# A change to a kernel

A Trainium2 kernel in raw Bass. Each change is traced through the code before it is run; then its result is given, and at the end why.

## The inputs

From the reference program:

~~~python
D_MODEL = 1024
BATCH = 1
SEQ = 512
DEPTH = 1
D_CONV = D_MODEL
CONV_WIDTH = 3
N_HEADS = 16
HEAD_DIM = 64
D_ATTN = N_HEADS * HEAD_DIM
ATTN_PATTERNS = ((128, 1), (512, 4), (2048, 16))
QB = 128
IN_COLS = 4 * D_CONV + 4 * D_ATTN + 2 * D_MODEL
EPS = 1e-6
NEG_INF = -1e30
FORCE_SCORE = 1e9
ROPE_THETA = 500000.0
Q_BLOCK = 128
A_HEADS = 8
A_KV_HEADS = 2
A_HEAD_DIM = 64
A_ROPE_DIM = A_HEAD_DIM // 4
CMP_LEN = 32
CMP_STRIDE = 16
CMP_HIDDEN = 256
SLC_LEN = 64
SLC_TOPK = 16
WINDOW = 512
A_WIDTH = A_HEADS * A_HEAD_DIM
A_KV_WIDTH = A_KV_HEADS * A_HEAD_DIM
B_HEADS = 8
Q_LORA = 256
KV_LORA = 128
B_NOPE = 64
B_ROPE = 32
B_V = 64
B_QK = B_NOPE + B_ROPE
B_WIDTH = B_HEADS * B_V
MIX_WIDTH = A_WIDTH + B_WIDTH
IN_SIZES = (A_WIDTH, A_KV_WIDTH, A_KV_WIDTH, A_KV_WIDTH, A_KV_WIDTH, A_KV_WIDTH, A_KV_WIDTH,
            3 * A_HEADS, Q_LORA, KV_LORA, B_ROPE)
IN_WIDTH = sum(IN_SIZES)
P_HEADS = 8
N_KEYS = 128
N_EXPERTS = N_KEYS * N_KEYS
P_KEY_DIM = 256
P_TOPK = 16
def setup_inputs(seed=0):
    out = dict(first_inputs(seed))
    for name, value in second_inputs(seed + 1).items():
        if name != "x":
            out[name + "_2"] = value
    return out
def setup_inputs(seed=0):
    import zlib
    import numpy as np
    out = dict(_drawn_inputs(seed))
    spreads = {}
    factors = {'norm_g': 3.433,
     'b_merge': 8.0,
     'norm1_gain_2': 3.031,
     'nsa_q_gain_2': 8.0,
     'nsa_kc_gain_2': 8.0,
     'nsa_ks_gain_2': 8.0,
     'nsa_kw_gain_2': 8.0,
     'mla_q_lora_gain_2': 5.789,
     'mla_kv_lora_gain_2': 5.125,
     'mla_q_gain_2': 6.065,
     'mla_k_gain_2': 5.643,
     'out_gain_a_2': 5.417,
     'out_gain_b_2': 5.332,
     'norm2_gain_2': 8.0,
     'peer_w_q_2': 5.375,
     'peer_sub_keys_2': 5.353,
     'peer_u_2': 5.925,
     'peer_v_2': 5.339}
    for name, (base, spread) in spreads.items():
        noise = np.random.default_rng([zlib.crc32(name.encode()), seed]).standard_normal(out[name].shape)
        drawn = base * np.exp(spread * noise) if base else spread * noise
        out[name] = __import__('jax').numpy.asarray(drawn.astype(out[name].dtype))
    for name, factor in factors.items():
        out[name] = (out[name] * factor).astype(out[name].dtype)
    return out
~~~

## The kernel

This version passes the check below. Parts that the changes do not touch are left out, as marked.

~~~python
from contextlib import ExitStack
import concourse.bass as bass
import numpy as np
from concourse import mybir
F32 = mybir.dt.float32
F32R = mybir.dt.float32r
BF16 = mybir.dt.bfloat16
I32 = mybir.dt.int32
U32 = mybir.dt.uint32
ALU = mybir.AluOpType
ACT = mybir.ActivationFunctionType
AX = mybir.AxisListType.X
P = 128
T = 512
TT = T // P
D = 1024
KC = D // P
EPS = 1e-6
NEG = -1e30
LOWEST = -3e38
# ... lines 21 to 37 left out
ROWS = 8
# ... lines 39 to 50 left out
N_CMP = 31
CMP_LEN = 32
# ... lines 53 to 60 left out
SCALE_A = 64.0 ** -0.5
SCALE_B = 96.0 ** -0.5
CONST = {}
def _consts():
    parts, at = [], 0
    def put(name, a):
        nonlocal at
        a = np.asarray(a, np.float32)
        full = np.zeros((P, a.shape[1]), np.float32)
        full[: a.shape[0]] = a
        CONST[name] = (at, at + a.shape[1])
        at += a.shape[1]
        parts.append(full)
# ... lines 74 to 78 left out
    for base in (0, 64):
        for i in range(8):
# ... lines 81 to 91 stand in the diff
    inv_a = np.float32(500000.0) ** (-np.arange(0, 16, 2, dtype=np.float32) / np.float32(16))
    inv_b = np.float32(500000.0) ** (-np.arange(0, 32, 2, dtype=np.float32) / np.float32(32))
    for base in (0, 64):
        f_a[base:base + 8] = inv_a
# ... lines 96 to 101 stand in the diff
    put("eps", np.full((P, 1), EPS))
# ... lines 103 to 110 left out
def _alibi():
# ... lines 112 to 115 left out
    slopes = np.exp2(-8.0 * np.arange(1, 17) / 16)
# ... lines 117 to 124 stand in the diff
        self.n = i * per + m
        self.turn = i * (per // RING) + m // RING
        self.slot = m % RING
        self.parts = (m, i, per)
    def ahead(self, by=AHEAD):
        m, i, per = self.parts
        return Job(m + by, i, per)
def two_layer_kernel(nc, tiles, x_t, consts, gains, alibi, positions, cmp_w1, cmp_w2, w_uq, w_ukv,
                     sub_keys, peer_u, peer_v, gates_dram, acts_dram, out, out_rows):
    ctx = ExitStack()
    with ctx:
        def sem(name):
            return ctx.enter_context(nc.semaphore(name))
        KB = 1024
        base = nc.sbuf_base if isinstance(nc.sbuf_base, int) else 0
        base = (base + 255) // 256 * 256
        def at(name, place, shape, dt=F32):
            return nc.alloc_sbuf_tensor_at(name, shape, dt, offset=base + int(place))
# ... lines 143 to 162 left out
        ms = cols("ms", 64)
        rstd = cols("rstd", 64)
# ... lines 165 to 170 left out
        rq_a = cols("rq_a", 32)
        rq_b = cols("rq_b", 32)
# ... lines 173 to 180 left out
        prod = at("prod", place, [P, T + 2])
# ... lines 182 to 184 left out
        kc_sq = cprob[:, 0:N_CMP]
# ... lines 186 to 189 left out
        R = (place + 63) // 64 * 64
# ... lines 191 to 200 left out
        bias = at("bias", A0 + 26 * KB, [P, 2, T])
# ... lines 202 to 207 left out
        sq = at("sq", R, [P, KC, T])
# ... lines 209 to 215 stand in the diff
        w1s = at("w1s", R, [P, 2, CMP_LEN // 2, 256])
        cqr = at("cqr", R + 32 * KB, [P, 2, T])
        ckvr = at("ckvr", R + 36 * KB, [P, T])
        krg = at("krg", R + 38 * KB, [P, T])
        kvc = at("kvc", R + 52 * KB, [P, 2, 2, T])
        ksw = at("ksw", R + 44 * KB, [P, 2, T])
        vsw = at("vsw", R + 48 * KB, [P, 2, T])
        qh = at("qh", R + 52 * KB, [P, 4, T])
        sqq = at("sqq", R + 60 * KB, [P, 4, T])
        sqk = at("sqk", R + 68 * KB, [P, 2, T])
        sqc = at("sqc", R + 72 * KB, [P, 3, T])
        rope = at("rope", R + 78 * KB, [P, 4, T])
# ... lines 228 to 232 left out
        kp = at("kp", R + 90 * KB, [P, 2, CMP_LEN // 2, 2 * N_CMP])
        hid = at("hid", R + 72 * KB, [P, 4, 2 * N_CMP])
# ... lines 235 to 244 stand in the diff
                     for n, places in enumerate([(18, 23), (28, 60), (65, 70), (0, 5)])]
# ... lines 246 to 273 left out
        rows = at("rows", R + 32 * KB, [P, ROWS, KC, P])
# ... lines 275 to 281 left out
        bank = [ctx.enter_context(nc.psum_tensor(f"bank{i}", [P, T], F32)) for i in range(8)]
        def k(name, rows=slice(0, P), cols=None):
            a, b = CONST[name]
            return con[rows, a:b] if cols is None else con[rows, a + cols.start:a + cols.stop]
        def g(name, j=0, rows=slice(0, P)):
            a = GAIN[name] + j
            return gain[rows, a:a + 1]
        ident, ones = k("ident"), k("ones")
# ... lines 290 to 295 left out
        setup_done, halfb_made = sem("setup_done"), sem("halfb_made")
        sq_made, ssq_made, ms_made, rstd_made = (sem(s) for s in ("sq_made", "ssq_made", "ms_made", "rstd_made"))
        sums_made, roots_made, rrow_made = (sem(s) for s in ("sums_made", "roots_made", "rrow_made"))
        diag_made, row_made, normed, hi_act, lo_act = (sem(s) for s in ("diag_made", "row_made", "normed", "hi_act", "lo_act"))
# ... lines 300 to 312 left out
        def S(name):
            if name not in named:
                named[name] = sem(name)
            return named[name]
# ... lines 317 to 324 left out
        def multiply(pe, j, hi, lo, before=None, chunks=range(KC), first=0):
# ... lines 326 to 341 left out
        def was_taken(eng, j):
# ... lines 343 to 352 stand in the diff
            for b in range(2):
# ... lines 354 to 366 left out
            return 8 * (i % 3) + 2 * qt + e
# ... lines 368 to 373 stand in the diff
                if y["cmp"] is not None and before % 3 == 0:
# ... lines 375 to 385 left out
        def pair_turn(pe, i, e):
            pe.wait_ge(S("p_scaled"), 8 * i + 4 * e + 4)
            for step in range(3):
# ... lines 389 to 391 left out
                for qt, col in PAIR_STEPS[step]:
                    for kb in range(qt + 1):
                        last = turn(pe, bank[4 + t % 2][:, col + kb * P:col + (kb + 1) * P],
                                    pair_prob[i % 4][e][:, QOFF[qt] + kb * P:QOFF[qt] + (kb + 1) * P], ident)
# ... lines 396 to 401 stand in the diff
                last = turn(pe, bank[7][0:64, qt * P:(qt + 1) * P], cprob[:, 64 * qt:64 * qt + 64], ident)
# ... lines 403 to 467 left out
        def _(pool):
# ... lines 469 to 477 left out
            def power(n_ms, n):
                pool.wait_ge(ms_made, n_ms)
                pool.tensor_tensor(rstd[:, 0:n], ms[:, 0:n], neg_half[:, 0:n], ALU.pow).then_inc(rstd_made, 1)
# ... lines 481 to 492 left out
            pool.dma_start(pos_i[:, :], positions.broadcast_to((P, T))).then_inc(S("pos_w2_landed"), 16)
# ... lines 494 to 511 stand in the diff
                               gates_dram[:, :, grp * GJ:(grp + 1) * GJ, :].rearrange("b p j t -> p b (j t)"))\
# ... lines 513 to 563 left out
        def _(pe):
# ... lines 565 to 655 left out
            pe.wait_ge(S("d_finished"), 4)
            for tt in range(TT):
# ... lines 658 to 702 stand in the diff
            for kv in range(2):
# ... lines 704 to 711 stand in the diff
# ... lines 712 to 715 left out
            for grp in range(2):
                for part in range(2):
                    last = pe.matmul(bank[3][32 * grp:32 * grp + N_CMP, 64 + 64 * grp:128 + 64 * grp],
                                     hid[:, 2 + part, grp * N_CMP:(grp + 1) * N_CMP], w2s[:, 1, part, :],
# ... lines 720 to 738 stand in the diff
            last.then_inc(row_made, 1)
            pe.wait_ge(S("kc_step"), 6)
            pe.matmul(bank[3][:, 320:320 + N_CMP], k("rot64"), kcr[:, :], start=True, stop=True).then_inc(S("kc_step"), 1)
            pe.wait_ge(S("w_mla_landed"), 32)
            def product(p):
                b = bank[p % 2]
                if p >= 2:
# ... lines 746 to 794 stand in the diff
# ... lines 795 to 838 left out
            last.then_inc(ssq_made, 1)
            u_job(1)
            def routes(tt):
# ... lines 842 to 844 left out
# ... lines 845 to 851 stand in the diff
# ... lines 852 to 927 left out
        def _(act):
# ... lines 929 to 997 left out
            with act.Fori(0, 4) as i:
                def J(m):
                    return Job(J_B + m, i, 8)
                for h in range(2):
# ... lines 1002 to 1012 left out
                    act.activation(mg_hi[:, bass.ds(i * 2 + h, 1), :], m1[:, :], ACT.Copy,
                                   scale=0.5).then_inc(mghi_made, 1)
# ... lines 1015 to 1023 left out
# ... lines 1024 to 1032 stand in the diff
                act.activation(dst, src, ACT.Square).then_inc(sm, 1)
            def rotary_tables():
                for j in range(2):
                    act.wait_ge(S("angles"), j + 1)
                    act.activation(rope[:, 2 * j + 1, :], angle[:, j, :], ACT.Sin).then_inc(S("rope_made"), 1)
                    act.activation(angle_abs[:, j, :], angle[:, j, :], ACT.Abs).then_inc(S("rope_made"), 1)
                for j in range(2):
                    act.wait_ge(S("rope_made"), 2 * j + 2)
                    act.activation(rope[:, 2 * j, :], angle_abs[:, j, :], ACT.Sin, scale=-1.0,
                                   bias=k("half_pi")).then_inc(S("rope_made"), 1)
            for m in range(14):
# ... lines 1044 to 1056 left out
                elif m == 3:
                    act.activation(krg[0:32, :], krg[0:32, :], ACT.Tanh, scale=0.5).then_inc(done, 1)
# ... lines 1059 to 1064 left out
            for b in range(2):
                act.wait_ge(S("vb_turned"), b + 1)
# ... lines 1067 to 1076 stand in the diff
                copy(hid[:, 2 * kv:2 * kv + 2, :],
# ... lines 1078 to 1080 left out
            square(kc_sq[:, :], bank[3][:, 0:N_CMP], S("kc_step"))
# ... lines 1082 to 1105 stand in the diff
                    act.wait_ge(S("p_negmax"), i + 1)
                for qt in range(TT):
                    s = slice(QOFF[qt], QOFF[qt] + QW[qt])
                    n = pair_col(i, e, qt)
                    act.activation(pair_prob[i % 4][e][:, s], pair_prob[i % 4][e][:, s], ACT.Exp,
                                   bias=negmax[:, n:n + 1], accum_out=den[:, n:n + 1]).then_inc(S("p_exp"), 1)
# ... lines 1112 to 1182 left out
            def scale_routes(tt):
# ... lines 1184 to 1186 left out
                for h in range(8):
                    act.activation(ssb[:, 2 * h:2 * h + 2, :],
                                   bank[4 + h // 2][:, (h % 2) * 256:(h % 2) * 256 + 256].rearrange("p (a n) -> p a n", a=2),
                                   ACT.Copy, scale=rstd[:, tt * 8 + h:tt * 8 + h + 1]).then_inc(S("routes_scaled"), 1)
            def copy_selection(tt):
# ... lines 1192 to 1194 left out
                else:
                    to = slice((tt - 1) * P, tt * P)
# ... lines 1197 to 1203 stand in the diff
            for slot in range(RING):
                act.sem_inc(acts_stored[slot], 16)
            act.wait_ge(S("x_step"), 1)
            for h in range(2):
                copy(xtok[:, 4 * h:4 * h + 4, :], bank[4 + h][:, :].rearrange("p (k d) -> p k d", k=4), S("x_step"))
# ... lines 1209 to 1215 stand in the diff
            for tt in range(TT):
# ... lines 1217 to 1304 left out
        def _(dve):
# ... lines 1306 to 1463 left out
                dve.tensor_tensor(res[:, kc, :], hg[:, kc, :], rrow[:, 0, :], ALU.mult).then_inc(S("h1_made"), 1)
# ... lines 1465 to 1504 left out
            for m in range(1, 14):
# ... lines 1506 to 1512 left out
                if m == 7:
                    dve.wait_ge(S("rope_made"), 6)
                    dve.wait_ge(S("shifted"), 32)
                    for kv in range(2):
                        for grp in range(2):
# ... lines 1518 to 1521 left out
                            pos = gain[:, at0:at0 + CMP_LEN // 2].unsqueeze(2).broadcast_to((P, CMP_LEN // 2, N_CMP))
# ... lines 1523 to 1526 left out
# ... lines 1527 to 1569 stand in the diff
                    dve.wait_ge(S("roped"), r_ - 1)
                tmp = rtmp[rows, r_ % 2, :]
                dve.tensor_tensor(tmp, bank[4 + r_ % 2][rows, :], rope[rows, 2 * table + 1, :], ALU.mult)\
                    .then_inc(S("rot_used"), 1)
# ... lines 1574 to 1599 stand in the diff
            apply_rope(5, ksw[:, 1, :])
# ... lines 1601 to 1606 left out
# ... lines 1607 to 1627 stand in the diff
# ... lines 1628 to 1669 left out
            def cmp_scale(c):
                step = S("c_step")
                dve.wait_ge(S("c_soft"), 4 * c + 4)
                dve.tensor_reduce(by_head(den), cmp_real, AX, ALU.add).then_inc(step, 1)
# ... lines 1674 to 1682 left out
            dve.wait_ge(S("rq_made"), 1)
# ... lines 1684 to 1701 stand in the diff
            def pair_scale(i):
# ... lines 1703 to 1718 left out
                if x["cmp"] is not None:
# ... lines 1720 to 1727 stand in the diff
# ... lines 1728 to 1758 left out
            dve.wait_ge(ssq_made, 3)
            dve.tensor_scalar(ms[:, 0:32], bank[7][:, 0:32], 1.0 / 256, EPS, ALU.mult, ALU.add).then_inc(ms_made, 1)
# ... lines 1761 to 1766 left out
            def mark(ins):
                q[0] += 1
# ... lines 1769 to 1775 stand in the diff
# ... lines 1776 to 1805 left out
                dve.tensor_copy(i16f[:, :, :], i16[:, :, :]).then_inc(S("i16_made"), 1)
# ... lines 1807 to 1836 left out
# ... lines 1837 to 1843 stand in the diff
# ... lines 1844 to 1938 left out
def lay_out(i):
    f = {k: np.asarray(v) for k, v in i.items()}
    w_in = _weights(f["w_in"][0])
    part = {n: w_in[8 * j:8 * j + 8] for j, n in enumerate("xc bg cg zc q k v za gc ga".split())}
# ... lines 1943 to 1947 left out
    q, kc, vc, ks, vs, kw, vw, gt, cq, ckv, kr = (w2[:, cut[j]:cut[j + 1]] for j in range(11))
    order = [h for c in range(4) for h in (c, c + 4)]
    qh = q.reshape(D, 8, 64)[:, order].reshape(D, 512)
# ... lines 1951 to 1956 stand in the diff
# ... lines 1957 to 1963 left out
    def put(name, v):
        gains[:v.shape[0], GAIN[name]:GAIN[name] + v.shape[1]] = v
# ... lines 1966 to 1970 left out
    for n, s in (("q", "nsa_q_gain_2"), ("kc", "nsa_kc_gain_2"), ("ks", "nsa_ks_gain_2"), ("kw", "nsa_kw_gain_2")):
# ... lines 1972 to 1979 stand in the diff
    pos = f["cmp_pos_2"][0].T
# ... lines 1981 to 1987 left out
    ukv = f["mla_w_ukv_2"][0].reshape(P, 8, 2, 64).transpose(0, 2, 1, 3)
    return dict(
# ... lines 1990 to 1996 stand in the diff
# ... lines 1997 to 2011 left out
~~~

## The check

Each version is built for the chip and then run in the instruction-level simulator with its race detector on. The run must end, and the outputs must be finite and agree with the reference within bounds. A version can fail by a data race, a semaphore race, a deadlock, NaN or inf, wrong values, a read of memory that it has not written, or a refusal by the build. The simulator fills memory that was never written with NaN and refuses most reads of bytes that still belong to an earlier tile.

## Change 1, to the kernel above

~~~diff
--- before.py
+++ after.py
@@ -81,11 +81,6 @@
             r[base + i, base + i + 8] = -1
             r[base + i + 8, base + i] = 1
     put("rot64", r.T)
-    r = np.zeros((P, 32))
-    for i in range(16):
-        r[64 + i + 16, i] = -1
-        r[64 + i, i + 16] = 1
-    put("rot32", r)
     put("iota", np.tile(np.arange(P), (P, 1)))
     f_a = np.zeros(P, np.float32)
     f_b = np.zeros(P, np.float32)
@@ -96,6 +91,8 @@
         f_a[base + 8:base + 16] = inv_a
     f_b[64:80] = inv_b
     f_b[80:96] = inv_b
+    f_b[96:112] = -inv_b
+    f_b[112:128] = inv_b
     put("freq", np.stack([f_a, f_b], 1))
     put("valid", (p[:, None] >= CMP_LEN - 1))
     put("half_pi", np.full((P, 1), np.pi / 2))
@@ -117,8 +114,8 @@
     b = -slopes[:, None, None] * delta[None] + np.log(np.maximum(n, 1))[None]
     return (np.where(n[None] > 0, b, NEG) / SCALE_A).astype(np.float32)
 GAIN = dict(norm_g=0, final_g=8, b_merge=16, conv_w=32, norm1=56, q=64, kc=65, ks=66, kw=67,
-            cq=68, ckv=70, mq=71, mk=72, out=73, norm2=81, pos=89)
-N_GAIN = 121
+            cq=68, ckv=70, mq=71, mk=72, out=73, norm2=81, pos=89, nope=121, width=122, half_width=123)
+N_GAIN = 124
 class Job:
     def __init__(self, m, i=0, per=RING):
         assert per % RING == 0
@@ -209,7 +206,11 @@
         sq2 = at("sq2", R + 16 * KB, [P, KC, T])
         hg = at("hg", R + 32 * KB, [P, KC, T])
         xn = at("xn", R + 52 * KB, [P, 2, T])
-        diag = at("diag", R + 86 * KB, [P, 8, P])
+        diag = at("diag", R + 86 * KB, [P, 2, P])
+        pick = at("pick", R + 87 * KB, [P, 160])
+        head_y = [at(f"head_y{n}", R + a * KB, [P, T]) for n, a in enumerate((40, 42))]
+        head_m = [at(f"head_m{n}", R + a * KB, [P, T]) for n, a in enumerate((28, 86))]
+        head_t = at("head_t", R + 88 * KB, [P, T])
         mean = at("mean", R + 48 * KB, [P, T])
         mend = at("mend", R + 50 * KB, [P, T])
         rrow = at("rrow", R + 86 * KB, [P, 2, T])
@@ -235,10 +236,10 @@
         hid_rows = at("hid_rows", R + 74 * KB, [P, 2, 256])
         vtb = at("vtb", R + 97.75 * KB, [P, 2, TT, P])
         rtmp = at("rtmp", R + 68 * KB, [P, 2, T])
-        wuq = at("wuq", R, [P, 2, 8 * 96])
-        wukv = at("wukv", R + 6 * KB, [P, 2, 8, 64])
+        wuq = at("wuq", R, [P, 2, 8, P])
+        wukv = at("wukv", R + 90 * KB, [P, 2, 8, 64])
         mv = at("mv", R + 10 * KB, [P, TT, T])
-        sqb = at("sqb", R + 18 * KB, [P, 2, T])
+        sqb = at("sqb", R + 18 * KB, [P, 5, T])
         mq = at("mq", 64 * KB, [P, 8, T])
         mk = at("mk", 80 * KB, [P, 8, T])
         pair_prob = [[at(f"pair_prob{n}_{e}", R + a * KB, [P, QALL]) for e, a in enumerate(places)]
@@ -343,10 +344,14 @@
             eng.wait_ge(taken[j.slot], j.turn + 2)
         def turn(pe, out, x, unit):
             return pe.transpose(out, x, unit)
-        def of_tiles(n):
-            return lambda t: t[:, 0:64].rearrange("p (t n) -> p t n", t=TT)[:, :, 0:n]
-        SMALL = [of_tiles(14), lambda t: t[0:N_CMP, 0:2], of_tiles(16)]
-        SMALL_MS = [3, 4, 6]
+        def window(kind, r, rows=slice(0, P)):
+            a = {"halves": 32, "one": 95, "two": 130}[kind] - r
+            return pick[rows, a:a + 32]
+        def of_heads(t):
+            return t[:, :].rearrange("p (t j r) -> p t j r", t=TT, j=4)[:, :, :, 0:2]
+        def K_ROW(h):
+            return 32 * (h // 2) + 2 + h % 2
+        hid_at = [slice(0, 2 * N_CMP), slice(64, 64 + 2 * N_CMP)]
         half = [slice(0, 64), slice(64, P)]
         PAIRS = []
         for c in range(4):
@@ -368,6 +373,9 @@
         def pair_scores(pe, i, step):
             x = PAIRS[i]
             before = 3 * i + step - 2
+            if i >= 8 and step == 0:
+                pe.wait_ge(S("roped"), 15)
+                pe.wait_ge(S("mk_normed"), 2 * (i - 8) + 2)
             if before >= 0:
                 pe.wait_ge(S("p_masked"), 8 * (before // 3) + MASKED[before % 3])
                 y = PAIRS[before // 3]
@@ -396,6 +404,7 @@
                 last.then_inc(S("p_turned"), 1)
         def cmp_turn(pe, c):
             pe.wait_ge(S("c_scaled"), c + 1)
+            pe.wait_ge(S("mk_normed"), 2 * c + 2)
             if c:
                 pe.wait_ge(S("c_copied"), c)
             for qt in range(TT):
@@ -494,18 +503,24 @@
             pool.dma_start(w2s[:, :, :, :], cmp_w2).then_inc(S("pos_w2_landed"), 16)
             pool.wait_ge(job_done, J_D + 1 + RING)
             pool.dma_start(w1s[:, :, :, :], cmp_w1).then_inc(S("w1_landed"), 16)
+            pool.wait_ge(S("h1_made"), 1 + KC)
+            pool.memset(pick[:, :], 0.0).then_inc(setup_done, 1)
+            for n, (rows_, cols_) in enumerate([(slice(0, 64), slice(32, 33)), (slice(64, P), slice(33, 34)),
+                                                (slice(0, P), slice(95, 96)), (slice(0, P), slice(130, 132))]):
+                pool.wait_ge(setup_done, 3 + n)
+                pool.memset(pick[rows_, cols_], 1.0).then_inc(setup_done, 1)
             for grp in range(2):
                 was_taken(pool, Job(J_D + 4 + grp))
             pool.dma_start(kvc[64:128, 0, :, 0:T - 1], kvc[0:64, 0, :, 1:T]).then_inc(S("shifted"), 16)
             pool.dma_start(kvc[0:64, 1, :, 0:T - 1], kvc[64:128, 1, :, 1:T]).then_inc(S("shifted"), 16)
             pool.wait_ge(S("hidden_made"), 2)
-            pool.dma_start(wuq[:, :, :], w_uq).then_inc(S("w_mla_landed"), 16)
+            pool.dma_start(wuq[:, :, :, :], w_uq).then_inc(S("w_mla_landed"), 16)
             pool.dma_start(wukv[:, :, :, :], w_ukv).then_inc(S("w_mla_landed"), 16)
             for c in range(1, 6):
                 add_up(sq, 3 * KC + c + 1, c)
             pool.wait_ge(job_done, J_F + 1 + RING)
             pool.dma_start(subk[:, :, :], sub_keys).then_inc(S("subk_landed"), 16)
-            power(7, 32)
+            power(1, 32)
             def load_gates(grp):
                 slot = grp % 2
                 pool.dma_start(wg[:, slot, :, :, :].rearrange("p b j t -> p b (j t)"),
@@ -658,45 +673,46 @@
                 last = turn(pe, bank[6][:, tt * 24:(tt + 1) * 24], krg[0:24, tt * P:(tt + 1) * P],
                                     k("ident", slice(0, 24), slice(0, 24)))
             last.then_inc(S("gates_turned"), 1)
-            pe.wait_ge(S("d_finished"), 14)
             halves = k("halves")
-            for tt in range(TT):
-                t = slice(tt * P, (tt + 1) * P)
-                for c in range(4):
-                    pe.matmul(bank[7][:, tt * 16 + 2 * c:tt * 16 + 2 * c + 2], sqq[:, c, t], halves,
-                              start=True, stop=True)
-                for c in range(2):
-                    pe.matmul(bank[7][:, tt * 16 + 8 + 2 * c:tt * 16 + 10 + 2 * c], sqk[:, c, t], halves,
-                              start=True, stop=True)
-                for c in range(2):
-                    pe.matmul(bank[7][:, tt * 16 + 12:tt * 16 + 13], sqc[:, c, t], ones[:, 0:1],
-                              start=(c == 0), stop=(c == 1))
-                last = pe.matmul(bank[7][:, tt * 16 + 13:tt * 16 + 14], sqc[:, 2, t], ones[:, 0:1],
-                                 start=True, stop=True)
+            def quarter(b, j, w, squares, first=False, last=False):
+                return pe.matmul(bank[b][32 * j:32 * j + 32, :], w, squares, start=first, stop=last)
+            pe.wait_ge(setup_done, 7)
+            pe.wait_ge(S("d_finished"), 13)
+            for j, (w, squares) in enumerate([(window("halves", 2), sqk[:, 0, :]), (window("halves", 2), sqk[:, 1, :]),
+                                              (window("one", 2), sqc[:, 0, :]), (window("one", 2), sqc[:, 2, :])]):
+                quarter(7, j, w, squares, first=True)
+            quarter(7, 2, window("one", 2), sqc[:, 1, :])
+            for j in range(4):
+                last = quarter(7, j, window("halves", 0), sqq[:, j, :], last=True)
             last.then_inc(ssq_made, 1)
             pe.wait_ge(S("kp_made"), 4)
             pe.wait_ge(S("w1_landed"), 16)
-            for kv in range(2):
-                for l in range(CMP_LEN // 2):
-                    last = pe.matmul(bank[kv][0:2 * N_CMP, 0:256], kp[:, kv, l, :], w1s[:, kv, l, :],
+            for l in range(CMP_LEN // 2):
+                for kv in range(2):
+                    last = pe.matmul(bank[kv][hid_at[kv], 0:256], kp[:, kv, l, :], w1s[:, kv, l, :],
                                      start=(l == 0), stop=(l == CMP_LEN // 2 - 1))
-                last.then_inc(S("hidden_made"), 1)
-            def row_unit(u, b, rows):
-                pe.wait_ge(diag_made, 4 * (u + 1) + (2 if u >= 6 else 0))
-                n = rows.stop - rows.start
+                    if l == CMP_LEN // 2 - 1:
+                        last.then_inc(S("hidden_made"), 1)
+            def rows_of(b, y, r, n, width):
+                for e in range(n):
+                    last = pe.matmul(bank[b][e * width:(e + 1) * width, :], ident[:, r + e:r + e + 1].broadcast_to((P, width)),
+                                     y[:, :], start=True, stop=True)
+                last.then_inc(row_made, 1)
+            def turn_heads(b, y):
                 for tt in range(TT):
-                    last = pe.matmul(bank[b][rows, tt * P:(tt + 1) * P], ones[:, 0:n],
-                                     diag[:, 4 * (u % 2) + tt, :], start=True, stop=True)
+                    last = turn(pe, bank[b][:, tt * P:(tt + 1) * P], y[:, tt * P:(tt + 1) * P], ident)
                 last.then_inc(row_made, 1)
             def rotate(r_, rows, w, x):
                 if r_ >= 2:
                     pe.wait_ge(S("rot_used"), r_ - 1)
                 pe.matmul(bank[4 + r_ % 2][rows, :], w, x, start=True, stop=True).then_inc(S("rot_made"), 1)
-            all_, low, high = slice(0, P), slice(0, 64), slice(64, P)
+            all_ = slice(0, P)
             was_taken(pe, Job(J_D + 12))
             pe.wait_ge(S("gates_turned"), 2)
-            row_unit(0, 6, all_)
-            row_unit(1, 2, all_)
+            pe.wait_ge(S("head_step"), 5)
+            rows_of(6, head_y[0], 66, 1, P)
+            rows_of(7, head_y[0], 98, 1, P)
+            turn_heads(2, head_y[0])
             pe.wait_ge(S("vtb_copied"), 2)
             for c in range(2):
                 rotate(c, all_, k("rot64"), qh[:, c, :])
@@ -704,8 +720,8 @@
                 pe.wait_ge(S("hid_made"), kv + 1)
                 for half in range(2):
                     last = turn(pe, bank[kv][:, 256 + 64 * half:256 + 64 * half + 2 * N_CMP],
-                                        hid_rows[0:2 * N_CMP, kv, half * P:(half + 1) * P],
-                                        k("ident", slice(0, 2 * N_CMP), slice(0, 2 * N_CMP)))
+                                        hid_rows[hid_at[kv], kv, half * P:(half + 1) * P],
+                                        k("ident", hid_at[kv], hid_at[kv]))
                 last.then_inc(S("hid_turned"), 1)
             pe.wait_ge(S("hid_copied"), 2)
             pe.wait_ge(S("pos_w2_landed"), 32)
@@ -720,19 +736,17 @@
                                      start=(part == 0), stop=(part == 1))
             last.then_inc(S("kc_step"), 1)
             pe.wait_ge(S("latents"), 2)
-            row_unit(2, 6, low)
-            row_unit(3, 6, high)
+            rows_of(6, head_y[0], 2, 2, 64)
             pe.wait_ge(S("latents"), 3)
-            row_unit(4, 2, low)
-            row_unit(5, 2, high)
+            rows_of(7, head_y[0], 34, 2, 64)
             for c in range(2, 4):
                 rotate(c, all_, k("rot64"), qh[:, c, :])
             pe.wait_ge(S("kc_step"), 5)
-            pe.matmul(bank[7][0:N_CMP, 96:98], kc_sq[:, :], halves, start=True, stop=True).then_inc(ssq_made, 1)
+            pe.matmul(bank[3][0:N_CMP, 384:386], kc_sq[:, :], halves, start=True, stop=True).then_inc(ssq_made, 1)
             pe.wait_ge(S("kw_normed"), 2)
             rotate(4, all_, k("rot64"), ksw[:, 0, :])
             rotate(5, all_, k("rot64"), ksw[:, 1, :])
-            pe.wait_ge(diag_made, 26)
+            pe.wait_ge(diag_made, 2)
             for grp in range(2):
                 last = pe.matmul(bank[3][64 * grp:64 * grp + 64, 256:256 + N_CMP], ones[0:N_CMP, 0:64],
                                  diag[0:N_CMP, grp, 0:N_CMP], start=True, stop=True)
@@ -746,49 +760,53 @@
                     pe.wait_ge(S("prod_taken"), p - 1)
                 if p < 8:
                     for c in range(2):
-                        last = pe.matmul(b[0:96, :], wuq[:, c, 96 * p:96 * p + 96], cqr[:, c, :],
-                                         start=(c == 0), stop=(c == 1))
-                elif p < 16:
-                    last = pe.matmul(b[0:64, :], wukv[:, 0, p - 8, :], ckvr[:, :], start=True, stop=True)
+                        last = pe.matmul(b[:, :], wuq[:, c, p, :], cqr[:, c, :], start=(c == 0), stop=(c == 1))
+                elif p < 12:
+                    j = p - 8
+                    last = pe.matmul(b[:, :], wukv[:, 0, 2 * j:2 * j + 2, :].rearrange("p h d -> p (h d)"), ckvr[:, :],
+                                     start=True, stop=True)
                 else:
-                    tt = p - 16
+                    tt = p - 12
                     last = pe.matmul(b[:, :], ckvr[:, tt * P:(tt + 1) * P],
                                      wukv[:, 1, :, :].rearrange("p h d -> p (h d)"), start=True, stop=True)
                 last.then_inc(S("prod_made"), 1)
-            def product_sums(p):
-                pe.wait_ge(S("prod_taken"), p + 1)
-                for tt in range(TT):
-                    last = pe.matmul(bank[6 + p // 8][:, 128 + tt * 16 + p:129 + tt * 16 + p],
-                                     sqb[0:96, p % 2, tt * P:(tt + 1) * P], ones[0:96, 0:1], start=True, stop=True)
+            def product_sums(part):
+                pe.wait_ge(S("prod_taken"), 4 * part + 4)
+                for j in range(4):
+                    if part < 2:
+                        last = quarter(6, j, window("one", part, slice(0, 96)), sqb[0:96, j, :], first=(part == 0))
+                    else:
+                        quarter(6, j, window("halves", 2), sqb[:, j, :])
+                if part == 2:
+                    pe.wait_ge(S("kr_step"), 1)
+                    for j in range(4):
+                        last = quarter(6, j, window("two", 2, slice(64, 96)), sqb[64:96, 4, :], last=True)
                 last.then_inc(S("mla_sums_made"), 1)
-            rot_rows = slice(64, 96)
-            for p in range(20):
+            for p in range(16):
                 product(p)
-                if 1 <= p <= 16:
-                    product_sums(p - 1)
-                if 2 <= p < 10:
-                    rotate(6 + p - 2, rot_rows, k("rot32", rot_rows), mq[rot_rows, p - 2, :])
-                if p == 12:
-                    pe.wait_ge(S("kr_step"), 3)
-                    rotate(14, rot_rows, k("rot32", rot_rows), krg[rot_rows, :])
+                if p in (4, 8, 12):
+                    product_sums(p // 4 - 1)
             pe.wait_ge(S("roped"), 6)
             pe.wait_ge(S("kc_step"), 10)
-            pe.wait_ge(S("prod_taken"), 20)
+            pe.wait_ge(S("prod_taken"), 16)
             for step in range(3):
                 pair_scores(pe, 0, step)
-            pe.wait_ge(S("rot_used"), 15)
-            for h in range(8):
-                if h >= 2:
-                    pe.wait_ge(S("mk_normed"), h - 1)
-                row_unit(6 + h, 4 + h % 2, slice(0, 96))
-            pe.wait_ge(S("roped"), 15)
-            pe.wait_ge(S("mk_normed"), 8)
             for step in range(3):
                 pair_scores(pe, 1, step)
+            pe.wait_ge(S("head_step"), 10)
+            turn_heads(7, head_y[1])
             for i in range(len(PAIRS)):
                 if i + 2 < len(PAIRS):
                     pair_scores(pe, i + 2, 0)
                     pair_scores(pe, i + 2, 1)
+                if i < 8:
+                    if i == 0:
+                        pe.wait_ge(S("rq_made"), 2)
+                    else:
+                        pe.wait_ge(S("mk_normed"), i)
+                    if i >= 2:
+                        pe.wait_ge(S("c_copied"), i // 2)
+                    rows_of(7, head_y[1], K_ROW(i), 1, 96)
                 pair_turn(pe, i, 0)
                 if PAIRS[i]["cmp"] is not None:
                     cmp_turn(pe, PAIRS[i]["cmp"])
@@ -845,7 +863,7 @@
                 last.then_inc(S("routes_made"), 1)
             pe.wait_ge(S("subk_landed"), 16)
             pe.wait_ge(S("x_step"), 3)
-            pe.wait_ge(ms_made, 7)
+            pe.wait_ge(ms_made, 1)
             routes(0)
             u_job(2)
             u_job(3)
@@ -1024,9 +1042,11 @@
             act.wait_ge(S("means_made"), 2)
             act.activation(rrow[:, 1, :], mean[:, :], ACT.Abs_reciprocal_sqrt, scale=-2.0).then_inc(roots_made, 1)
             root(3, 0, 4, D)
-            def small_root(n):
-                act.wait_ge(ms_made, SMALL_MS[n])
-                act.activation(SMALL[n](rstd), SMALL[n](ms), ACT.Abs_reciprocal_sqrt).then_inc(S("small_roots"), 1)
+            def head_root(n, b, width, half_width):
+                act.activation(head_y[n][:, :], bank[b][:, :], ACT.Abs_reciprocal_sqrt, scale=width, bias=k("eps"))\
+                    .then_inc(S("head_step"), 1)
+                act.activation(head_m[n][:, :], bank[b][:, :], ACT.Identity, scale=half_width, bias=k("half_eps"))\
+                    .then_inc(S("head_step"), 1)
             def copy(dst, src, sm, scale=1.0):
                 act.activation(dst, src, ACT.Copy, scale=scale).then_inc(sm, 1)
             def square(dst, src, sm):
@@ -1067,10 +1087,11 @@
                 copy(vtb[:, b, :, :], bank[4 + b][:, :].rearrange("p (t v) -> p t v", t=TT), S("vtb_copied"))
             for m in (12, 13):
                 make_hi(act, Job(J_D + m).ahead(RING))
-            small_root(0)
+            act.wait_ge(ssq_made, 1)
+            head_root(0, 7, g("width"), g("half_width"))
             for kv in range(2):
                 act.wait_ge(S("hidden_made"), kv + 1)
-                act.activation(hid_rows[0:2 * N_CMP, kv, :], bank[kv][0:2 * N_CMP, 0:256],
+                act.activation(hid_rows[hid_at[kv], kv, :], bank[kv][hid_at[kv], 0:256],
                                ACT.Gelu_apprx_tanh).then_inc(S("hid_made"), 1)
             for kv in range(2):
                 act.wait_ge(S("hid_turned"), kv + 1)
@@ -1082,24 +1103,27 @@
             for grp in range(2):
                 rows = slice(32 * grp, 32 * grp + N_CMP)
                 copy(vcs[rows, 64 * grp:64 * grp + 64], bank[3][rows, 64 + 64 * grp:128 + 64 * grp], S("kc_step"))
-            small_root(1)
-            for p in range(20):
+            act.wait_ge(S("kc_root"), 1)
+            act.activation(rstd[0:N_CMP, 0:2], ms[0:N_CMP, 0:2], ACT.Abs_reciprocal_sqrt).then_inc(S("kc_root"), 1)
+            square(sqb[64:96, 4, :], krg[64:96, :], S("kr_step"))
+            for p in range(16):
                 act.wait_ge(S("prod_made"), p + 1)
                 b = bank[p % 2]
-                if 2 <= p < 16:
-                    act.wait_ge(S("mla_sums_made"), p - 1)
                 if p < 8:
-                    copy(mq[0:96, p, :], b[0:96, :], S("set_aside"), g("mq", 0, slice(0, 96)))
-                    square(sqb[0:96, p % 2, :], b[0:96, :], S("prod_taken"))
-                elif p < 16:
-                    copy(mk[0:64, p - 8, :], b[0:64, :], S("set_aside"), g("mk", 0, slice(0, 64)))
-                    if p < 10:
-                        square(sqb[64:96, p % 2, :], krg[64:96, :], S("kr_step"))
-                    square(sqb[0:64, p % 2, :], b[0:64, :], S("prod_taken"))
+                    copy(mq[:, p, :], b[:, :], S("set_aside"), g("mq"))
+                    if p >= 4:
+                        act.wait_ge(S("mla_sums_made"), 1)
+                    square(sqb[0:96, p % 4, :], b[0:96, :], S("prod_taken"))
+                elif p < 12:
+                    for e in range(2):
+                        copy(mk[0:64, 2 * (p - 8) + e, :], b[half[e], :], S("set_aside"), g("nope", 0, half[e]))
+                    act.wait_ge(S("mla_sums_made"), 2)
+                    square(sqb[:, p - 8, :], b[:, :], S("prod_taken"))
                 else:
-                    copy(mv[:, p - 16, :], b[:, :], S("prod_taken"))
-            small_root(2)
-            act.wait_ge(S("roped"), 15)
+                    copy(mv[:, p - 12, :], b[:, :], S("prod_taken"))
+            act.wait_ge(S("mla_sums_made"), 3)
+            head_root(1, 6, 1.0 / 96, -0.5 / 96)
+            act.wait_ge(S("roped"), 7)
             copy(mk[64:96, :, :], krg[64:96, :].unsqueeze(1).broadcast_to((32, 8, T)), S("kr_step"))
             def pair_exp(i, e):
                 if e == 0:
@@ -1197,7 +1221,7 @@
                     copy(selT[:, 0:3, to], bank[4][:, 0:3 * P].rearrange("p (n t) -> p n t", n=3), S("sel_copied"))
                     copy(selT[:, 3:5, to], bank[4][:, P:3 * P].rearrange("p (n t) -> p n t", n=2), S("sel_copied"), -1.0)
             def widen(tt, half):
-                act.wait_ge(S("i16_made"), tt + 1)
+                act.wait_ge(S("i16_made"), tt + 2)
                 ii = i16f[:, :, :].rearrange("p (h a) k -> p h a k", a=2)[:, :, half, :]
                 act.activation(i_wide[tt // 2][:, 8 * half:8 * half + 8, :, :],
                                ii.unsqueeze(3).broadcast_to((P, 8, 16, 16)), ACT.Copy).then_inc(S("i_widened"), 1)
@@ -1209,7 +1233,7 @@
             act.wait_ge(ssq_made, 3)
             u_job(0)
             u_job(1)
-            act.wait_ge(rstd_made, 4)
+            act.wait_ge(rstd_made, 2)
             scale_routes(0)
             u_job(2)
             u_job(3)
@@ -1527,43 +1551,35 @@
             dve.tensor_scalar(gate[:, :], bank[6][:, 0:TT * 24], 0.5, 0.5, ALU.mult, ALU.add).then_inc(S("gates_turned"), 1)
             for m in (12, 13):
                 make_lo(dve, Job(J_D + m).ahead(RING))
-            dve.wait_ge(ssq_made, 1)
-            def by_tile(t, a, b):
-                return t.rearrange("p (t n) -> p t n", t=TT)[:, :, a:b]
-            for a, b, width in ((0, 12, 64), (12, 13, 256), (13, 14, 128)):
-                dve.tensor_scalar(by_tile(ms[:, 0:64], a, b), by_tile(bank[7][:, 0:64], a, b), 1.0 / width, EPS,
-                                  ALU.mult, ALU.add).then_inc(ms_made, 1)
-            def small_newton(n):
-                y, m, t = SMALL[n](rstd), SMALL[n](ms), SMALL[n](prod)
-                dve.wait_ge(S("small_roots"), n + 1)
-                dve.tensor_tensor(t, y, y, ALU.mult).then_inc(S("small_step"), 1)
-                dve.wait_ge(S("small_step"), 2 * n + 1)
-                dve.scalar_tensor_tensor(out=t, in0=t, scalar=-0.5, in1=m, op0=ALU.mult, op1=ALU.mult)\
-                    .then_inc(S("small_step"), 1)
-                dve.wait_ge(S("small_step"), 2 * n + 2)
+            def head_newton(n):
+                y, m, t, step = head_y[n][:, :], head_m[n][:, :], head_t[:, :], S("head_step")
+                dve.wait_ge(step, 5 * n + 2)
+                dve.tensor_tensor(t, y, y, ALU.mult).then_inc(step, 1)
+                dve.wait_ge(step, 5 * n + 3)
+                dve.tensor_tensor(t, t, m, ALU.mult).then_inc(step, 1)
+                dve.wait_ge(step, 5 * n + 4)
+                dve.scalar_tensor_tensor(out=y, in0=t, scalar=1.5, in1=y, op0=ALU.add, op1=ALU.mult).then_inc(step, 1)
+            def kc_newton():
+                y, m, t, step = rstd[0:N_CMP, 0:2], ms[0:N_CMP, 0:2], prod[0:N_CMP, 0:2], S("kc_root")
+                dve.wait_ge(step, 2)
+                dve.tensor_tensor(t, y, y, ALU.mult).then_inc(step, 1)
+                dve.wait_ge(step, 3)
+                dve.scalar_tensor_tensor(out=t, in0=t, scalar=-0.5, in1=m, op0=ALU.mult, op1=ALU.mult).then_inc(step, 1)
+                dve.wait_ge(step, 4)
                 dve.scalar_tensor_tensor(out=y, in0=t, scalar=1.5, in1=y, op0=ALU.add, op1=ALU.mult)\
                     .then_inc(rstd_made, 1)
-                dve.wait_ge(rstd_made, n + 1)
-            small_newton(0)
-            dve.tensor_scalar(by_tile(rq_a[:, :], 0, 8), by_tile(rstd[:, 0:64], 0, 8), SCALE_A, None,
-                              ALU.mult).then_inc(S("rq_made"), 1)
-            def diag_unit(u, col, per=16):
-                if u >= 2:
-                    dve.wait_ge(row_made, u - 1 + (u > 6))
-                for tt in range(TT):
-                    dve.tensor_scalar(diag[:, 4 * (u % 2) + tt, :], ident, rstd[:, tt * per + col:tt * per + col + 1],
-                                      None, ALU.mult).then_inc(diag_made, 1)
-            diag_unit(0, 12)
-            diag_unit(1, 13)
+                dve.wait_ge(rstd_made, 1)
+            head_newton(0)
             dve.wait_ge(row_made, 1)
             for c in range(2):
                 dve.scalar_tensor_tensor(out=cqr[:, c, :], in0=cqr[:, c, :], scalar=g("cq", c), in1=bank[6][:, :],
                                          op0=ALU.mult, op1=ALU.mult).then_inc(S("latents"), 1)
-            diag_unit(2, 8)
             dve.wait_ge(row_made, 2)
-            dve.scalar_tensor_tensor(out=ckvr[:, :], in0=ckvr[:, :], scalar=g("ckv"), in1=bank[2][:, :],
+            dve.scalar_tensor_tensor(out=ckvr[:, :], in0=ckvr[:, :], scalar=g("ckv"), in1=bank[7][:, :],
                                      op0=ALU.mult, op1=ALU.mult).then_inc(S("latents"), 1)
-            diag_unit(3, 9)
+            dve.wait_ge(row_made, 3)
+            dve.tensor_scalar(rq_a[:, :].rearrange("p (t j r) -> p t j r", t=TT, j=4), of_heads(bank[2]), SCALE_A, None,
+                              ALU.mult).then_inc(S("rq_made"), 1)
             def apply_rope(r_, x, rows=slice(0, P), table=0):
                 dve.wait_ge(S("rot_made"), r_ + 1)
                 if r_ >= 2:
@@ -1574,26 +1590,32 @@
                 dve.tensor_tensor(x, x, rope[rows, 2 * table, :], ALU.mult).then_inc(S("rope_half"), 1)
                 dve.wait_ge(S("rope_half"), r_ + 1)
                 dve.tensor_tensor(x, x, tmp, ALU.add).then_inc(S("roped"), 1)
-            diag_unit(4, 10)
-            diag_unit(5, 11)
+            def rope_rows(n, x):
+                low, high = slice(64, 96), slice(96, P)
+                tmp = rtmp[low, n % 2, :]
+                dve.wait_ge(S("roped"), 6 + n - 1)
+                dve.tensor_tensor(tmp, x[high, :], rope[high, 3, :], ALU.mult).then_inc(S("rope_half"), 1)
+                dve.tensor_tensor(x[low, :], x[low, :], rope[low, 2, :], ALU.mult).then_inc(S("rope_half"), 1)
+                dve.wait_ge(S("rope_half"), 6 + 2 * n + 2)
+                dve.tensor_tensor(x[low, :], x[low, :], tmp, ALU.add).then_inc(S("roped"), 1)
             for c in range(2):
                 apply_rope(c, qh[:, c, :])
             dve.wait_ge(row_made, 4)
             dve.scalar_tensor_tensor(out=ksw[:, 0, :], in0=ksw[:, 0, :], scalar=g("ks"), in1=bank[6][:, :],
                                      op0=ALU.mult, op1=ALU.mult).then_inc(S("kw_normed"), 1)
-            dve.wait_ge(row_made, 6)
-            dve.scalar_tensor_tensor(out=ksw[:, 1, :], in0=ksw[:, 1, :], scalar=g("kw"), in1=bank[2][:, :],
+            dve.wait_ge(row_made, 5)
+            dve.scalar_tensor_tensor(out=ksw[:, 1, :], in0=ksw[:, 1, :], scalar=g("kw"), in1=bank[7][:, :],
                                      op0=ALU.mult, op1=ALU.mult).then_inc(S("kw_normed"), 1)
             for c in range(2, 4):
                 apply_rope(c, qh[:, c, :])
             dve.wait_ge(ssq_made, 2)
-            dve.tensor_scalar(ms[0:N_CMP, 0:2], bank[7][0:N_CMP, 96:98], 1.0 / 64, EPS, ALU.mult, ALU.add)\
-                .then_inc(ms_made, 1)
-            small_newton(1)
+            dve.tensor_scalar(ms[0:N_CMP, 0:2], bank[3][0:N_CMP, 384:386], 1.0 / 64, EPS, ALU.mult, ALU.add)\
+                .then_inc(S("kc_root"), 1)
+            kc_newton()
             for grp in range(2):
                 dve.tensor_scalar(diag[0:N_CMP, grp, 0:N_CMP], k("ident", slice(0, N_CMP), slice(0, N_CMP)),
                                   rstd[0:N_CMP, grp:grp + 1], None, ALU.mult).then_inc(diag_made, 1)
-            dve.wait_ge(row_made, 7)
+            dve.wait_ge(row_made, 6)
             dve.scalar_tensor_tensor(out=kcr[:, :], in0=kcr[:, :], scalar=g("kc"), in1=bank[3][:, 256:256 + N_CMP],
                                      op0=ALU.mult, op1=ALU.mult).then_inc(S("kc_step"), 1)
             apply_rope(4, ksw[:, 0, :])
@@ -1607,21 +1629,14 @@
             dve.tensor_tensor(kcr[:, :], kcr[:, :], at_ends(0), ALU.mult).then_inc(S("kc_step"), 1)
             dve.wait_ge(S("kc_step"), 9)
             dve.tensor_tensor(kcr[:, :], kcr[:, :], kc_tmp[:, :], ALU.add).then_inc(S("kc_step"), 1)
-            r96 = slice(64, 96)
+            both = slice(64, P)
+            dve.wait_ge(S("kr_step"), 1)
+            dve.tensor_scalar(krg[both, :], krg[both, :], g("mk", 0, both), None, ALU.mult).then_inc(S("kr_step"), 1)
+            dve.wait_ge(S("kr_step"), 2)
+            rope_rows(0, krg)
             for h in range(8):
-                if h == 7:
-                    dve.wait_ge(S("mla_sums_made"), 8)
-                    dve.tensor_scalar(by_tile(ms[:, 0:64], 0, 8), by_tile(bank[6][:, 128:192], 0, 8), 1.0 / 96, EPS,
-                                      ALU.mult, ALU.add).then_inc(ms_made, 1)
                 dve.wait_ge(S("prod_taken"), h + 1)
-                apply_rope(6 + h, mq[r96, h, :], r96, 1)
-            dve.wait_ge(S("kr_step"), 2)
-            dve.tensor_scalar(krg[r96, :], krg[r96, :], g("mk", 0, r96), None, ALU.mult).then_inc(S("kr_step"), 1)
-            dve.wait_ge(S("kr_step"), 3)
-            apply_rope(14, krg[r96, :], r96, 1)
-            dve.wait_ge(S("mla_sums_made"), 16)
-            dve.tensor_scalar(by_tile(ms[:, 0:64], 8, 16), by_tile(bank[7][:, 128:192], 8, 16), 1.0 / 96, EPS,
-                              ALU.mult, ALU.add).then_inc(ms_made, 1)
+                rope_rows(1 + h, mq[:, h, :])
             causal, cmask = k("causal"), k("cmp_mask")
             def pair_mask(i, step):
                 x = PAIRS[i]
@@ -1684,18 +1699,12 @@
             dve.wait_ge(S("c_padded"), 1)
             for step in range(3):
                 pair_mask(0, step)
-            small_newton(2)
-            dve.tensor_scalar(by_tile(rq_b[:, :], 0, 8), by_tile(rstd[:, 0:64], 0, 8), SCALE_B, None,
-                              ALU.mult).then_inc(S("rq_made"), 1)
-            dve.wait_ge(S("kr_step"), 4)
-            for h in range(9):
-                if h < 8:
-                    diag_unit(6 + h, 8 + h)
-                if h:
-                    dve.wait_ge(row_made, 7 + h)
-                    dve.tensor_tensor(mk[0:96, h - 1, :], mk[0:96, h - 1, :], bank[4 + (h - 1) % 2][0:96, :], ALU.mult)\
-                        .then_inc(S("mk_normed"), 1)
-            dve.wait_ge(S("rq_made"), 2)
+            head_newton(1)
+            def scale_head(h):
+                if h == 0:
+                    dve.wait_ge(S("kr_step"), 3)
+                dve.wait_ge(row_made, 7 + h + 1)
+                dve.tensor_tensor(mk[0:96, h, :], mk[0:96, h, :], bank[7][0:96, :], ALU.mult).then_inc(S("mk_normed"), 1)
             def gates_of(n):
                 return gate[:, :].rearrange("p (t e n) -> p t e n", t=TT, e=2)[:, :, :, n:n + 1]\
                     .rearrange("p t e n -> p t (e n)")
@@ -1720,8 +1729,14 @@
                     cmp_scale(x["cmp"])
             for step in range(3):
                 pair_mask(1, step)
+            dve.wait_ge(row_made, 7)
+            dve.tensor_scalar(rq_b[:, :].rearrange("p (t g j) -> p t j g", t=TT, j=4), of_heads(bank[7]), SCALE_B, None,
+                              ALU.mult).then_inc(S("rq_made"), 1)
+            dve.wait_ge(S("rq_made"), 2)
             for i in range(len(PAIRS)):
                 pair_scale(i)
+                if i < 8:
+                    scale_head(i)
                 if i + 2 < len(PAIRS):
                     for step in range(3):
                         pair_mask(i + 2, step)
@@ -1769,7 +1784,7 @@
                 ins.then_inc(step, 1)
             iota = k("iota")
             dve.tensor_copy(counts[:, :, :], iota[:, 0:16].unsqueeze(2).broadcast_to((P, 16, 16)))\
-                .then_inc(S("i16_counts"), 1)
+                .then_inc(S("i16_made"), 1)
             for n in range(1, U_FIRST):
                 u_job(n)
             for tt in range(TT):
@@ -1837,7 +1852,7 @@
                 then(dve.tensor_scalar(ca[:, 1, :, :], vci[:, :, :], 15, None, ALU.bitwise_and))
                 then(dve.tensor_copy(caf[:, :, :, :], ca[:, :, :, :]))
                 if tt == 0:
-                    dve.wait_ge(S("i16_counts"), 1)
+                    dve.wait_ge(S("i16_made"), 1)
                 then(dve.tensor_tensor(eq[:, :, :, :],
                                        caf[:, :, :, :].rearrange("p a h k -> p (a h) k").unsqueeze(2).broadcast_to((P, 16, 16, 16)),
                                        counts[:, :, :].unsqueeze(1).broadcast_to((P, 16, 16, 16)), ALU.is_equal))
@@ -1951,6 +1966,7 @@
     krg = np.zeros((D, P), w2.dtype)
     krg[:, 0:24] = gt
     krg[:, 64:96] = kr
+    krg[:, 96:112], krg[:, 112:128] = kr[:, 16:], kr[:, :16]
     d = np.concatenate([cq, ckv, krg, kc[:, :64], vc[:, :64], kc[:, 64:], vc[:, 64:], ks, kw, vs, vw, qh], 1)
     wo2 = f["w_out_2"][0]
     wo2 = np.concatenate([wo2[:512].reshape(8, 64, D)[order].reshape(512, D), wo2[512:]], 0)
@@ -1972,8 +1988,15 @@
         put(n, np.concatenate([f[s][0], f[s][0]])[:, None])
     put("cq", chunks(f["mla_q_lora_gain_2"][0]))
     put("ckv", chunks(f["mla_kv_lora_gain_2"][0]))
-    put("mq", f["mla_q_gain_2"][0][:, None])
-    put("mk", f["mla_k_gain_2"][0][:, None])
+    def with_rotated(a):
+        return np.concatenate([a, a[..., 80:96], a[..., 64:80]], -1)
+    put("mq", with_rotated(f["mla_q_gain_2"][0])[:, None])
+    put("mk", with_rotated(f["mla_k_gain_2"][0])[:, None])
+    put("nope", np.tile(f["mla_k_gain_2"][0][:64], 2)[:, None])
+    width = np.full(P, 64.0)
+    width[66], width[98] = 256, 128
+    put("width", 1 / width[:, None])
+    put("half_width", -0.5 / width[:, None])
     ga = f["out_gain_a_2"][0].reshape(8, 64)[order].reshape(512)
     put("out", chunks(np.concatenate([ga, f["out_gain_b_2"][0]])))
     put("norm2", chunks(f["norm2_gain_2"][0]))
@@ -1990,7 +2013,7 @@
         tiles=tiles, x_t=f["x"][0].T.reshape(KC, P, T).transpose(1, 0, 2), consts=CONSTS, gains=gains,
         alibi=_alibi(), positions=f["positions_2"],
         cmp_w1=cmp_w1, cmp_w2=cmp_w2.transpose(2, 0, 1, 3),
-        w_uq=f["mla_w_uq_2"][0].reshape(2, P, 768).transpose(1, 0, 2), w_ukv=ukv,
+        w_uq=with_rotated(f["mla_w_uq_2"][0].reshape(2, P, 8, 96)).transpose(1, 0, 2, 3), w_ukv=ukv,
         sub_keys=f["peer_sub_keys_2"][0].transpose(3, 0, 1, 2).reshape(P, 16, P),
         peer_u=f["peer_u_2"][0].reshape(P * P, D), peer_v=f["peer_v_2"][0].reshape(P * P, D),
     )
~~~

### Trace

1. The hunks in order.
 - Constants: `rot32` goes; `f_b[96:128]` gains `-inv_b, inv_b`.
 - Gains: `nope`, `width`, `half_width`; N_GAIN 124.
 - SBUF: `diag` shrinks to 2 tiles (1 KB at R+86K); new `pick` (R+87K, 640 B), `head_y` (R+40K, R+42K), `head_m` (R+28K, R+86K), `head_t` (R+88K); `wuq` becomes 8 KB; `wukv` moves to R+90K; `sqb` has 5 slots.
 - Helpers `window`, `of_heads`, `K_ROW`, `hid_at`; new waits in `pair_scores` and `cmp_turn`.
 - Pool: `pick` memsets on `setup_done`; `power(1, 32)`.
 - PE: sums by `quarter`, `rows_of`, `turn_heads`; 16 products instead of 20; k rows moved into the pair loop.
 - ACT: `head_root`, new product loop; `widen` waits one higher.
 - DVE: `head_newton`, `kc_newton`, `rope_rows`, `scale_head`; `i16_counts` becomes `i16_made`.
 - Host: `krg` columns 96:128, gains, `w_uq`.

2. Window arithmetic. `window(kind, r)` starts at base minus r, so column r of the window is `pick` column base. "halves" base 32: columns 32 (rows 0-63) and 33 (rows 64-127) give output rows r, r+1. "one" base 95: row r only; with r=2 it covers 93..124, holding only column 95. "two" base 130: columns 130, 131 are both ones; r=2 covers 128..159, within 160. "halves" r=2 covers 30..61; r=0 covers 32..63. "one" r=0 covers 95..126 and r=1 94..125. No window takes a stray one.

3. Accumulation in bank 7. Each quarter j writes partitions 32j..32j+31, all 512 columns. The first matmul has start=True; later ones add. The Trainium skill's PSUM page says the zero region is bank × written quadrants, so quarters are independent. Quarter 2 gets cq chunks 0 and 1 in row 66; quarter 3 gets ckv in row 98; quarters 0 and 1 get ks in rows 2,3 and kw in rows 34,35; q goes to rows 32j, 32j+1. Zero window columns write zeros, so all 32 rows are defined. `width[66]`=256 and `width[98]`=128 match. Row 66 is `rows_of(6, head_y[0], 66, 1, P)`, row 98 goes to bank 7, rows 2,3 to bank 6, rows 34,35 to bank 7: these match cq, ckv, ks, kw in DVE.

 The wait fell from `d_finished` 14 to 13. m==3 increments `done`, as krg is Tanh'd; the other jobs' increments are in left-out lines. Squares exist for 4+2+3=9 chunks. Whether 13 covers all nine cannot be counted from the print, as the body of `for m in range(14)` is not shown.

4. `pick` setup. Pool waits `h1_made` 1+KC, memsets zero (setup_done increments once), then waits 3+n and memsets. The first wait of 3 requires two earlier increments plus the zero memset; the last gives 7, which PE awaits. Memset zero must be the third increment: the earlier two lie in left-out lines, and the sum 2+1+4=7 agrees with `pe.wait_ge(setup_done, 7)`. The partition slices start at 0 or 64. The region R+87K..87.625K lies in the second half of `rrow` (R+86K..90K), which is [P,2,T]: row 0 is 86-88K, row 1 is 88-90K. `h1_made` counts the multiplies by `rrow[:, 0, :]`, one per kc, plus one. Waiting for all closes the overlap with `pick`.

5. Overlays of `head_*`. `head_y` at R+40..44K: `krg` is R+38..40K, `ksw` R+44..48K, `cqr` 32..36, `ckvr` 36..38, so among the printed tiles 40..44K is otherwise `hg` (32..48K) and `rows` later. `hg` was finished with `h1_made`. `head_m[0]` at R+28..30K: `w1s` is 2·16·256·4 = 32 KB, R..R+32K. Question: does `head_m0` overwrite w1s?
 w1s is loaded from Pool after `job_done` J_D+1+RING. In `w1s[:, kv, l, :]` the byte offset is kv·16K + l·1K, so R+28..30K holds kv=1, l=12 and 13. ACT's `head_root(0, 7, ...)` writes `head_m[0]` after only `act.wait_ge(ssq_made, 1)`. On PE the matmuls reading w1s come after `last.then_inc(ssq_made, 1)`, behind `kp_made` and `w1_landed`.

6. Test of that overlap. PE order: quarters, `last.then_inc(ssq_made, 1)`, then `pe.wait_ge(S("kp_made"), 4)`, `pe.wait_ge(S("w1_landed"), 16)`, then l=0..15 with kv=0,1 reading `w1s[:, kv, l, :]`. ACT order: `ssq_made` 1, head_root writes `head_y[0]` and `head_m[0]`, and only then `hidden_made`. `head_m[0]` is a [P, T] float32 tile, 2 KB at R+28K, and `w1s` is declared `at("w1s", R, [P, 2, CMP_LEN // 2, 256])`.
 Does w1s have a narrower dtype? `def at(name, place, shape, dt=F32)`: no dtype is passed, so the size is 2·16·256·4 = 32768 bytes, ending exactly where `cqr` begins at R+32K. The overlap is real: bytes 28K..30K belong to kv=1, l=12,13.
 The only edge from the hidden matmuls to ACT is `hidden_made`, awaited after `head_root`. The ACT write of `head_m[0]` is therefore unordered with the PE reads of w1s at l=12,13.

7. Could some other wait order it? ACT's preceding waits include those of `make_hi(... J_D + 12, 13 ...)` on `job_done` and of `vb_turned`, which concern PE work that precedes this point on the PE queue; `job_done` and `vb_turned` increments printed for PE precede the hidden matmuls. No wait before `head_root` can reach the last hidden matmuls: on PE the next increments after them are `hidden_made`, then `row_made`, and `rows_of` needs `head_step` 5, which itself needs `head_root`.
 Conversely the write is not before the load in any useful way: if it were, the load by Pool's DMA would race instead. ACT carries no wait on `w1_landed` that is printed. So on the usual schedule ACT, released by ssq_made, writes 512 columns while PE streams 32 matmuls of 256 columns; l=12 kv=1 is the 26th. The activation starts close to PE's first reads, so l=12,13 would probably also see wrong weights.

8. The other places, briefly.
 - `head_y[1]` R+42K and `head_m[1]` R+86K: the latter lies in `diag`'s 1 KB and part of `pick`. 86..88K covers diag (86..87K) and pick (87..87.625K). `head_root(1, ...)` waits `mla_sums_made` 3, after the last `window` read by quarter; diag's last PE read precedes those in the PE queue. It closes on `act.wait_ge(S("mla_sums_made"), 3)`.
 - `wuq` R..R+8K and `mv` R+10K..18K lie in w1s, loaded after `hidden_made` 2. `head_m[0]` at 28K is the end of `sqb` (18K..28K): 5·2 KB ends at 28K exactly, no overlap.
 - `wukv` R+90..94K lies over `kp` (2·16·62·4 = 7936 B from R+90K), read only by the hidden matmuls, so `hidden_made` 2 closes it.

9. Semaphores. `row_made`: cq 1, ckv 2, turn 3, ks 4, kw 5, kc 6, turn 7, k rows 8..15; `scale_head(h)` waits 8+h. `rstd_made`: kc_newton gives 1 and power 2, matching `act.wait_ge(rstd_made, 2)`. `head_step` runs 5 per unit, so PE's 5 and 10 fit. `kc_step` keeps its sequence. `roped` runs 6 then 7 (krg) then 15; ACT's 7 fits, and `rope_half` at 6+2n+2 fits two per call.
 `pair_turn` for i comes after `rows_of` for i, whose wait is `mk_normed` i, made by `scale_head(i-1)` after `pair_scale(i-1)`: no cycle is seen.

10. Weighing. The certain fault is the unordered pair `act.activation(head_m[n]...)` at R+28K against PE's `w1s[:, 1, 12, :]` and `w1s[:, 1, 13, :]`. It is met early, before any output value is formed. Wrong hidden values would follow only after the race has been reported. The `d_finished` 13 wait remains undecided from the printed lines but ranks lower. The forecast is a data race on SBUF.

Verdict before the run: it fails with a data race (chance of passing: 6 in 100).

### Result

The version failed with a data race.

~~~text
RaceCondition: Single-core race (core 0)
READ(w1s_112) without proper synchronization with prior op WRITE(head_m0_106) which is Activation instruction #403, but this READ is only synchronized with Activation instructions through #396.
Prior Instruction I-13535 : ACT Activation out=[dt.float32@head_m0_106_set:[[512, 128], [1, 512]]] in=[dt.float32@bank7_set:[[512, 128], [1, 512]], dt.float32@con_55_set+519:[[1156, 128], [1, 1]], dt.float32@gain_56_set+123:[[124, 128], [1, 1]], 0] func=ActivationFunctionType.Identity  update:S[head_step]++1
Current Instruction I-2782 :  PE Matmult out=[dt.float32@bank1_set+32768:[[512, 62], [1, 256]]] in=[dt.float32@w1s_112_set+7168:[[8192, 128], [1, 256]], dt.float32@kp_129_set+1736:[[1984, 128], [1, 62]]] start_tensor_calc=False stop_tensor_calc=False tile_size=(128, 64) tile_position=(0, 64) 
~~~

## Trying a fix

Steps 5 to 7 found this fault. The prior write, ACT's `Identity` into `head_m0_106`, is `head_root(0, ...)`. PE's read at `w1s_112` offset 7168 is 4096 + 12 * 256: kv=1, l=12, at R+28K. A repair can give `head_m[0]` two free KB; R+70K, read-out `sqk`, serves.

~~~diff
--- before.py
+++ after.py
@@ -210,5 +210,5 @@
         pick = at("pick", R + 87 * KB, [P, 160])
         head_y = [at(f"head_y{n}", R + a * KB, [P, T]) for n, a in enumerate((40, 42))]
-        head_m = [at(f"head_m{n}", R + a * KB, [P, T]) for n, a in enumerate((28, 86))]
+        head_m = [at(f"head_m{n}", R + a * KB, [P, T]) for n, a in enumerate((70, 86))]
         head_t = at("head_t", R + 88 * KB, [P, T])
         mean = at("mean", R + 48 * KB, [P, T])
~~~

PE increments `ssq_made` after its last read of `sqk`, and ACT waits for that before `head_root(0, ...)`. The new tile covers R+70K to R+72K and ends where `hid` starts. `rtmp` shares it, but is first written by `apply_rope`, after `head_newton(0)` on DVE. No count changes. A left-out tile on those bytes is unlikely; a later fault hidden behind this early race, in the pair loop or the second root, is the larger risk. Chance of passing: 77 in 100.

The patched version passed the check.

The pass confirms that `head_m[0]` at R+70K no longer meets PE's reads of `w1s`; the patched version was not run on a chip. The patch cures the fault without a new wait and gives up nothing of the change. Calling the 2 KB at R+70K free was partly a guess, since tiles in left-out lines could lie there, as the forecast granted. The printed lines show no other place to mend.

## Why change 1 failed

The rule comes from the message: a read needs an order with a prior write of its bytes. Before the change, the first small root wrote `rstd`, outside `w1s`, so it needed no order with PE's reads of `w1s`.

A chip would likely be harmed (not run): the weights would be overwritten by `head_m[0]`. The Trainium skill's architecture page says engines run in parallel and unsynchronized access to the same memory is a real hazard.

The trace in hindsight. The forecast was right. Steps 5 to 7 decided it. The 26th matmul recounts: 2·12 + 2.
Step 4 is false in "lies in the second half of `rrow`": `pick` at R+87K is in row 0, 86 to 88K, the first half of `rrow`. Step 8 is false in that it calls `mv` "loaded after `hidden_made` 2": `mv` is written by ACT's `copy(mv[:, p - 12, :], ...)`, though still after `hidden_made` 2. Step 8 also says that `head_m[1]` lies over "part of `pick`"; by its own figures it covers all of `pick`. Step 7 is false in "increments printed for PE": PE's increments of `job_done` and `vb_turned` stand in left-out lines, so their place before the hidden matmuls was inferred; the message reports the missing order itself.
Steps 3 and 4 rested on left-out lines: the `d_finished` count and the first two `setup_done` increments. The patched version keeps both, so its pass settles those doubts for the simulator.

To carry over. When a new scratch tile is placed by hand over another buffer, compute its byte range in that buffer. Then check that its write is ordered, directly or through a chain of waits, after the last access to those bytes, or that its own last use is ordered before the buffer is filled. A semaphore that the reading engine raises before its reads does not order a write after them.
